# A change to a kernel

A Trainium2 kernel in raw Bass. Each change is traced through the code before it is run; then its result is given, and at the end why.

## The inputs

From the reference program:

~~~python
D_MODEL = 1024
BATCH = 1
SEQ = 512
DEPTH = 2
DEC_BATCH = 8
DEC_SEQ = 1
PAST_LEN = 2048
PAGE_SIZE = 128
N_A = DEPTH // 2
N_B = DEPTH - N_A
MIX_W = D_MODEL
MEM_W = D_MODEL // 4
TOK_W = MIX_W - MEM_W
H_A = 6
DH_A = TOK_W // H_A
H_B = 6
DV_B = TOK_W // H_B
DQK_B = DV_B // 2
H_M = 4
DH_M = MEM_W // H_M
N_MEM = 256
CHUNK = 128
Q_BLOCK = 128
N_GROUPS = 4
EXP_PER_GROUP = 4
N_EXPERTS = N_GROUPS * EXP_PER_GROUP
TOP_K_IN_GROUP = 2
D_EXPERT = D_MODEL // 4
ALPHA = (2.0 * DEPTH) ** 0.25
BETA = (8.0 * DEPTH) ** -0.25
LN_EPS = 1e-5
F32 = jnp.float32
A_SPLITS = (TOK_W, TOK_W, TOK_W, TOK_W, H_A, H_A, MEM_W)
B_SPLITS = (2 * H_B * DQK_B, MEM_W)
KV_SPLITS = (2 * H_B * DQK_B, H_B * DV_B)
A_IN = sum(A_SPLITS)
B_IN = sum(B_SPLITS)
KV_W = sum(KV_SPLITS)
kernel_name = 'yoco_mlstm_diffattn_hmoe_step'
~~~

The reference program's inputs, by name, type and shape:

~~~text
x_prompt: float32 [1, 512, 1024]
x_sample: float32 [8, 1, 1024]
mem_prompt: float32 [1, 256, 1024]
cache_mem_k: float32 [2, 8, 256, 4, 64]
cache_mem_v: float32 [2, 8, 256, 4, 64]
state_mlstm_C: float32 [1, 8, 6, 128, 128]
state_mlstm_n: float32 [1, 8, 6, 128]
state_mlstm_m: float32 [1, 8, 6]
cache_k: float32 [160, 128, 2, 6, 64]
cache_v: float32 [160, 128, 6, 128]
page_table: int32 [8, 16]
w_in_a: float32 [1, 1024, 3340]
b_igate: float32 [1, 6]
b_fgate: float32 [1, 6]
w_in_b: float32 [1, 1024, 1024]
lambda_qk: float32 [1, 4, 64]
subln_g: float32 [1, 128]
w_kv_shared: float32 [1024, 1536]
w_mem_kv: float32 [2, 1024, 512]
w_out: float32 [2, 1024, 1024]
ln_mix_g: float32 [2, 1024]
ln_mix_b: float32 [2, 1024]
ln_ffn_g: float32 [2, 1024]
ln_ffn_b: float32 [2, 1024]
w_group: float32 [2, 1024, 4]
b_group: float32 [2, 4]
w_router: float32 [2, 1024, 16]
b_router: float32 [2, 16]
w_e1: float32 [2, 16, 1024, 256]
w_e3: float32 [2, 16, 1024, 256]
w_e2: float32 [2, 16, 256, 1024]
~~~

## The kernel

This version passes the check below. Parts that the changes do not touch are left out, as marked.

~~~python
from contextlib import ExitStack
import numpy as np
import concourse.bass as bass
import concourse.mybir as mybir
F32 = mybir.dt.float32
I32 = mybir.dt.int32
U32 = mybir.dt.uint32
ALU = mybir.AluOpType
ACT = mybir.ActivationFunctionType
AX = mybir.AxisListType
P = 128
D = 1024
KC = D // P
SEQ = 512
NB = 8
TOK = SEQ + NB
HALF = TOK // 2
PT = SEQ // P
NT = PT + 1
H = 6
HM = 4
DM = 64
NMEM = 256
MT = NMEM // P
TOKW = 768
# ... lines 26 to 45 left out
WRING = 5
PAST = 2048
PAGES = PAST // P
N_PHYS = 160
RING = 4
SLAB = KC * 512
def rows(t):
# ... lines 53 to 58 stand in the diff
        CONSTS[name] = (sum(p.shape[1] for p in parts), a.shape[1])
        parts.append(a.astype(np.float32))
    r, c = np.arange(P)[:, None], np.arange(P)[None, :]
    add("ident", r == c)
    add("ones", np.ones((P, P)))
    add("upper", r <= c)
    add("before", r < c)
# ... lines 66 to 91 left out
        self.sem, self.n = sem, 0
# ... lines 93 to 96 left out
def build(nc, I, O, stop=None):
    ctx = ExitStack()
    with ctx:
        def sb(name, shape, dt=F32, c=ctx):
            return c.enter_context(nc.sbuf_tensor(name, shape, dt))
        def sem(name):
            return ctx.enter_context(nc.semaphore(name))
        C = sb("C", [P, CONST_ARRAY.shape[1]])
        def const(name, r0=0, r1=P, c0=0, c1=None):
            at, n = CONSTS[name]
            return C[r0:r1, at + c0:at + (n if c1 is None else c1)]
        ident = const("ident")
        X = sb("X", [P, NT, D])
        XT = sb("XT", [P, KC, TOK])
        CAT = sb("CAT", [P, KC, TOK])
        MEMKT = sb("MEMKT", [P, 2, MT, NMEM])
        MEMV = sb("MEMV", [P, 2, MT, NMEM])
        MQ = sb("MQ", [P, MT, TOK])
# ... lines 115 to 120 left out
        def at(name, offset, shape, dt=F32):
            return nc.alloc_sbuf_tensor_at(name, shape, dt, offset=base + offset)
        W2 = at("W2", 49152, [P, 4, KC, 256])
        WOUT0 = at("WOUT0", 16384, [P, 2, KC, 512])
        PB = [ctx.enter_context(nc.psum_tensor(f"bank{i}", [P, 512], F32)) for i in range(8)]
        proj_done = sem("proj_done")
        proj_act = sem("proj_act")
        proj_dve = sem("proj_dve")
# ... lines 129 to 139 left out
        def make_units(units):
            for u in units:
                u["n"] = units_done[0]
                units_done[0] += 1
                evac[u["by"]] += 1
                u["emptied"] = evac[u["by"]]
# ... lines 146 to 148 left out
        def quarter_outs(width, dsts, funcs):
            return [(lambda b, j=j: b[32 * j:32 * j + NB, 0:width // 4], dsts[j], funcs[j]) for j in range(4)]
        def natural_unit(slab_n, t, outs, by, col=0, width=512, src=XT):
            r = rows(t)
            return dict(slab=slab_n, m=r, w=width, by=by, quarters=t == PT,
                        lhsT=lambda w, k: src[:, k, t * P:t * P + r],
                        rhs=lambda w, k: w[:, k, col:col + width], outs=outs)
# ... lines 156 to 158 left out
        def sem_a(name):
            lent.append(nc.alloc_semaphore(name))
# ... lines 161 to 227 left out
        def feature_pair(n, c, dst, banks):
            return [dict(slab=n, m=P, w=HALF, by=("act", "dve")[i], bank=banks[i],
                         lhsT=lambda w, k: w[:, k, c * P:(c + 1) * P],
                         rhs=lambda w, k, i=i: XT[:, k, i * HALF:(i + 1) * HALF],
                         outs=[(lambda b: b[:, 0:HALF], dst[:, i * HALF:(i + 1) * HALF], ACT.Copy)]) for i in range(2)]
# ... lines 233 to 235 left out
        def row_units(n, by, outs, banks):
            return [dict(slab=n, m=P, w=256, by=by, bank=banks[t],
                         lhsT=lambda w, k, t=t: XT[:, k, t * P:(t + 1) * P], rhs=lambda w, k: w[:, k, :],
                         outs=[outs(t)]) for t in range(PT)]
# ... lines 240 to 244 left out
        def sample_unit(n, dsts, func, bank):
            return [dict(slab=n, m=NB, w=256, by="act", bank=bank, quarters=True,
                         lhsT=lambda w, k: XT[:, k, SEQ:TOK], rhs=lambda w, k: w[:, k, :],
                         outs=quarter_outs(256, dsts, [func] * 4))]
# ... lines 249 to 252 left out
        def mem_units(c, banks):
            dst = (MKN, MEMV[:, 0, :, :])[c]
            return [dict(slab=W_MEM[c], m=P, w=256, by=("act", "dve")[t], bank=banks[t],
                         lhsT=lambda w, k, t=t: MEMT[:, k, t * P:(t + 1) * P], rhs=lambda w, k: w[:, k, :],
                         outs=[(lambda b: b[:, 0:256], dst[:, t, :], ACT.Copy)]) for t in range(MT)]
# ... lines 258 to 279 left out
        def emptied(u):
# ... lines 281 to 290 left out
        with nc.Block() as block:
            @block.sync
            def _(sp):
# ... lines 294 to 307 left out
                def values_back(s):
                    sp.wait_ge(*emptied((first_vs + after_num[1] + after_num[3])[0 if s == 0 else 1 + 5 * (s - 1)]))
# ... lines 310 to 316 left out
                for c in range(2):
                    sp.dma_start(XT[:, 4 * c:4 * c + 4, :], I["xT"][:, 4 * c:4 * c + 4, :]).then_inc(x_in[c], 16)
# ... lines 319 to 358 left out
                sp.wait_ge(proj_act, evac["act"])
                sp.wait_ge(proj_dve, evac["dve"])
# ... lines 361 to 364 left out
            def _(pe):
                def project(units):
                    for u in units:
                        if u["prev"] is not None:
                            pe.wait_ge(*emptied(u["prev"]))
# ... lines 370 to 375 left out
                                    last = nc.tensor.matmul(PB[u["bank"]][32 * j:32 * j + H, 0:HALF], WG[:, k, H * (j // 2):H * (j // 2) + H],
                                                            XT[:, k, (j % 2) * HALF:(j % 2 + 1) * HALF], start=(k == 0), stop=(k == KC - 1))
# ... lines 378 to 385 left out
                                    last = nc.tensor.matmul(PB[u["bank"]][32 * j:32 * j + NB, 0:64], u["lhsT"](w, k), u["rhs"](w, k)[:, j * 64:(j + 1) * 64],
                                                            start=(k == 0), stop=(k == KC - 1))
                                continue
                            last = nc.tensor.matmul(PB[u["bank"]][:, 0:u["w"]], u["lhsT"](w, k), u["rhs"](w, k),
                                                    start=(k == 0), stop=(k == KC - 1))
                        last.then_inc(proj_done, 1)
                def turned_keys():
                    for t in range(MT):
                        pe.wait_ge(*emptied(after_num[5][t]))
# ... lines 395 to 411 left out
                for h in range(H):
                    if h == 0:
                        for u in first_v[2:3] + first_qk:
                            pe.wait_ge(*emptied(u))
                    else:
                        for u in after_num[h - 1][-4:]:
                            pe.wait_ge(*emptied(u))
# ... lines 419 to 432 left out
                    pe.wait_ge(*emptied(unit_on(h, 4)))
                    pe.wait_ge(*emptied(unit_on(h, 5)))
                    for u in first_v if h < 2 else before_num[2 * (h // 2) - 1]:
                        pe.wait_ge(*emptied(u))
# ... lines 437 to 450 left out
                    pe.wait_ge(*emptied((first_vs + after_num[1] + after_num[3])[(0, 1, 6)[h // 2]]))
                    nc.tensor.transpose(SMALLS[:, 2 * NB:3 * NB], V1[0:NB, PT, h, 0:P], const("ident", 0, NB, 0, NB))
                    pe.wait_ge(*emptied(after_num[2 * (h // 2)][0]))
                    nc.tensor.transpose(SMALLS[:, 3 * NB:4 * NB], SO[0:NB, PT, h * P:(h + 1) * P], const("ident", 0, NB, 0, NB))
# ... lines 455 to 460 left out
                    pe.wait_ge(*emptied(unit_on(h, 6)))
# ... lines 462 to 466 left out
            def _(act):
                link = act_chain.link
                def empty(units):
                    for u in units:
                        if u["by"] == "act":
# ... lines 472 to 474 left out
                            last.then_inc(proj_act, 1)
# ... lines 476 to 497 left out
                for h in range(H):
# ... lines 499 to 506 left out
                    nc.scalar.activation(CN[:, h, :], PB[7][:, 0:P + 1], ACT.Copy, scale=QSCALE).then_inc(cn_out, 1)
# ... lines 508 to 514 left out
                    nc.scalar.activation(CAT[:, h, 0:SEQ], PB[6][:, :], ACT.Copy).then_inc(tokt_out, 1)
                act.wait_ge(mk_done, 1)
                nc.scalar.activation(MEMKT[:, 0, :, :].rearrange("p a n -> p (a n)"), PB[4][:, :], ACT.Copy).then_inc(mk_evac, 1)
            @block.vector
            def _(dve):
# ... lines 520 to 522 left out
                def empty(units):
                    for u in units:
                        if u["by"] == "dve":
                            dve.wait_ge(proj_done, u["n"] + 1)
                            for cut, dst, func in u["outs"]:
                                last = nc.vector.tensor_copy(dst, cut(PB[u["bank"]]))
                            last.then_inc(proj_dve, 1)
# ... lines 530 to 533 left out
                dve.wait_ge(*emptied(gate_unit[0]))
# ... lines 535 to 549 left out
                ttt(SR[:, 1, :], IG[:, SEQ:TOK], SLM[:, 1, :], ALU.subtract).then_inc(gates_c, 1)
# ... lines 551 to 557 left out
                tsc(DG[:, 3 * H * NB:3 * H * NB + H], const("ident", 0, H, 0, H), ROWM[:, SEQ - 1:SEQ], None, ALU.mult).then_inc(gates_b, 1)
# ... lines 559 to 573 left out
                def products(h):
                    if h == 0:
                        dve.wait_ge(norm_in, 16)
                    dve.wait_ge(*emptied((first_qk if h == 0 else after_num[h - 1])[-2]))
# ... lines 578 to 593 left out
                for h in range(H):
# ... lines 595 to 612 left out
                    for u in before_num[2 * (h // 2)]:
                        dve.wait_ge(*emptied(u))
# ... lines 615 to 639 left out
        def memory_attention(l):
            with ExitStack() as st:
# ... lines 642 to 656 left out
                with nc.Block() as block:
# ... lines 658 to 735 left out
                    def _(act):
# ... lines 737 to 743 left out
                        for hh in range(HM):
# ... lines 745 to 747 left out
                            nc.scalar.activation(PMT[:, hh % 2, 1, :], PB[5][:, :], ACT.Copy).then_inc(mt_out, 1)
# ... lines 749 to 751 left out
                            nc.scalar.activation(CAT[head_rows(hh), H + hh // 2, 0:SEQ], PB[6 + hh % 2][head_rows(hh), :],
                                                 ACT.Copy).then_inc(mo_out, 1)
# ... lines 754 to 758 left out
                    def _(dve):
# ... lines 760 to 775 left out
                        def sample_heads():
# ... lines 777 to 787 left out
                            ttt(CAT[:, 0:H, SEQ:TOK], acc, rden, ALU.mult).then_inc(smp_done, 1)
# ... lines 789 to 880 left out
        cat_flat = CAT[:, :, :].rearrange("p k n -> p (k n)")
# ... lines 882 to 904 left out
        def output_and_norm(l):
            with ExitStack() as st:
# ... lines 907 to 914 left out
                with nc.Block() as block:
# ... lines 916 to 974 left out
                    def _(act):
                        for i, t in enumerate(ORDER):
                            deviation_step(nc, act, t, n0 + i, LNS)
                            if i == NT - 1:
                                act.wait_ge(lgt_ready, 2 * l + 1)
                                nc.scalar.activation(LT[:, 0:(PT - 1) * P], PB[2][0:20, 0:(PT - 1) * P], ACT.Copy)
                                nc.scalar.activation(LT[:, SEQ:TOK], PB[2][0:20, 3 * P:3 * P + NB], ACT.Copy).then_inc(lgt_out, 1)
                            transposed_out(nc, act, t, n0 + i)
                        act.wait_ge(lgt_ready, 2 * l + 2)
                        nc.scalar.activation(LT[:, (PT - 1) * P:SEQ], PB[3][0:20, 0:P], ACT.Copy).then_inc(lgt_out, 1)
# ... lines 985 to 1006 left out
        def route(l, R):
# ... lines 1008 to 1012 left out
            with nc.Block() as block:
# ... lines 1014 to 1021 left out
                def _(pe):
# ... lines 1023 to 1033 left out
                    nc.tensor.matmul(PB[4][:, 0:NE], const("ones"), OTH[:, NT, :], start=True, stop=True).then_inc(rk_ready, 1)
                    nc.tensor.matmul(PB[3][:, 0:NT * NE], const("before"), MS[:, 2, :, :].rearrange("p t e -> p (t e)"),
                                     start=True, stop=False)
# ... lines 1037 to 1048 left out
                def _(act):
# ... lines 1050 to 1053 left out
                    if l == 0:
                        for n in range(4):
                            c, t = divmod(n, MT)
                            act.wait_ge(mem1_ready, n + 1)
                            nc.scalar.activation((MKN1, MEMV[:, 1, :, :])[c][:, t, :], PB[(0, 1, 5, 6)[n]][:, 0:256], ACT.Copy).then_inc(mem1_out, 1)
                        act.wait_ge(mem1_ready, 5)
                        nc.scalar.activation(MEMKT[:, 1, :, :].rearrange("p a n -> p (a n)"), PB[7][:, :], ACT.Copy).then_inc(mem1_out, 1)
# ... lines 1061 to 1161 left out
        def experts(l, R):
# ... lines 1163 to 1181 left out
            def on_pe(pe):
                def turn(g):
# ... lines 1184 to 1230 left out
            def on_act(act):
                def rows_in(g):
                    act.dma_start(XG[:, g % 3, :], XS[g * P:(g + 1) * P, :]).then_inc(xg_in[g % 3], 16)
                def turned(g):
# ... lines 1235 to 1237 left out
                    nc.scalar.activation(XGT[:, g % 2, 0:4, :].rearrange("p k n -> p (k n)"), PB[0][:, :], ACT.Copy).then_inc(xgt_out, 1)
                    if g + 3 < NG:
                        rows_in(g + 3)
                def down(g):
# ... lines 1242 to 1244 left out
                    nc.scalar.activation(YB[g % 2][:, 0:512], PB[5][:, :], ACT.Copy).then_inc(y_out, 1)
# ... lines 1246 to 1286 left out
        def extra_tiles(l, R):
# ... lines 1288 to 1333 left out
            def on_act(act):
                def body(k, n):
                    act.wait_ge(ov_t, n + 1)
                    nc.scalar.activation(XOT[:, 0:4, :], PB[0][:, :].rearrange("p (k n) -> p k n", k=4)[:, :, 0:OVR], ACT.Copy).then_inc(ov_tc, 1)
# ... lines 1338 to 1340 left out
                    nc.scalar.activation(YO[:, 0:512], PB[5][0:OVR, :], ACT.Copy).then_inc(ov_yc, 1)
# ... lines 1342 to 1348 left out
                nc.scalar.activation(R["SW2"][0:1, 3, 0:1], R["SW2"][0:1, 3, 0:1], ACT.Copy).then_inc(y_all, 1)
# ... lines 1350 to 1367 left out
        def combination(l, R):
# ... lines 1369 to 1384 left out
            def on_act(act, behind=None):
                def weigh(i):
# ... lines 1387 to 1389 left out
                    nc.scalar.activation(YG[0:r, i, 0, :], YG[0:r, i, 0, :], ACT.Copy, scale=WT2[0:r, 0, t:t + 1]).then_inc(y_weighed, 1)
# ... lines 1391 to 1451 left out
            return dict(sp=on_sp, pool=on_pool, act=on_act, dve=on_dve, first=n0)
        def feed_forward(l):
# ... lines 1454 to 1458 left out
            R = dict(LG=t("LG", [P, NT, 20]), GHV=t("GHV", [P, NT, 4]), T4=t("T4", [P, 2, NT, 4]), O5=t("O5", [P, 2, NT * 20]), M5=t("M5", [P, 2, NT * 5]),
# ... lines 1460 to 1467 left out
        def half_slab(n):
# ... lines 1469 to 1472 left out
            return src[:, :, 0:TOKW].rearrange("p k (a s d) -> s p k a d", a=2, s=3)[n % 4]
# ... lines 1474 to 1484 left out
        Q12 = at("Q12", 81920, [P, H, TOK])
        K12 = at("K12", 94400, [P, H, TOK])
        VN = at("VN", 106880, [P, NT, TOKW])
        QD = at("QD", 122240, [P, H, NB, 32])
        KNEW = at("KNEW", 128384, [P, H, NB])
        VNEW = at("VNEW", 128576, [P, TOKW])
# ... lines 1491 to 1498 left out
        MD = at("MD", 135104, [P, 2, 3, 2])
        EPSC = at("EPSC", 135168, [P, 1])
        JUNK = at("JUNK", 135200, [P, P])
        PGS = at("PGS", 0, [P, 4, 4 * TOKW])
        PW = at("PW", 65536, [P, 2, 2, SEQ])
        PM = at("PM", 65536, [P, 2, PT, NMEM])
# ... lines 1505 to 1515 stand in the diff
        units = []
        def feature_units(n, place, dst):
            return [dict(slab=n, place=place, m=P, w=HALF, by=("act", "dve")[half],
                         lhsT=lambda w, k, j=j: w[:, k, j * P:(j + 1) * P],
                         rhs=lambda w, k, half=half: XT[:, k, half * HALF:(half + 1) * HALF],
                         outs=[(lambda b: b[:, 0:HALF], dst[:, j if n == 3 else 3 * j + n % 4, half * HALF:(half + 1) * HALF], ACT.Copy)])
                    for j in range(2) for half in range(2)]
        def value_unit(t, c):
            if t < PT:
                return natural_unit(7 + c, t, [(lambda b: b[:, 0:256], VN[:, t, c * 256:(c + 1) * 256], ACT.Copy)], "act", width=256)
            return natural_unit(7 + c, PT, quarter_outs(256, [VN[0:NB, PT, c * 256 + j * 64:c * 256 + (j + 1) * 64] for j in range(4)], [ACT.Copy] * 4), "act", width=256)
        Q_AT = [(0, 1), (2, 1), (3, 1)]
        for c in range(3):
            units.append(dict(slab=c, place=Q_AT[c], m=NB, w=256, by="act", quarters=True,
                              lhsT=lambda w, k: XT[:, k, SEQ:TOK], rhs=lambda w, k: w[:, k, :],
                              outs=quarter_outs(256, [QSN[:, (c + 3 * (j // 2)) * P + 64 * (j % 2):(c + 3 * (j // 2)) * P + 64 * (j % 2) + 64] for j in range(4)], [ACT.Copy] * 4)))
        units += [value_unit(PT, c) for c in range(3)]
        TURNED = len(units)
        units.append(dict(by="dve", outs=[(lambda b, f=f, q=q: b[DM * q:DM * q + DM, NB * f:NB * f + NB],
                                           QD[DM * q:DM * q + DM, f, :, 2 * f + q], ACT.Copy) for f in range(H) for q in range(2)]))
# ... lines 1536 to 1541 stand in the diff
        EARLY = len(units)
        units += feature_units(1, (1, 2), Q12)
        PAIR1 = len(units)
        units += feature_units(2, (0, 2), Q12)
        PAIR2 = len(units)
        units += feature_units(3, (1, 3), MQ)
        base_act, base_dve = evac["act"], evac["dve"]
        make_units(units)
# ... lines 1550 to 1556 stand in the diff
        NLOAD = 2 * PAGES + 4 + 2 * PAGES
        POSTS = 4
        items = [("tile", i) for i in range(V0, U0)] + [("unit", i) for i in range(U0, EARLY)]
        late = {n: 1 for n in (0, 1, 2, 3, 5, 7, 9, 11, 16, 18, 20, 21)}
        at_unit = EARLY
        for n in range(len(turns)):
            items.append(("weights", n))
            for step in ("values", None):
                if (step is None) < late.get(n, 0):
                    items.append(("unit", at_unit))
                    at_unit += 1
                if step:
                    items.append(("values", n))
            if n - 18 in range(POSTS):
                items.append(("post", n - 18))
        assert at_unit == nu
        items += [("post", h) for h in range(POSTS, H)]
        for hh in range(HM):
            items += [("mem", hh), ("memv", hh)]
        cost = {"tile": 3.6, "unit": 3.6, "weights": 2.0, "values": 1.4, "post": 2.0, "mem": 3.0, "memv": 3.5}
        stream = [("k", g, p, half) for g in range(2) for p in range(PAGES) for half in range(2)]
        for g in range(2):
            stream += [("v", g, p) for p in range(PAGES)] + [("vown", g), ("pf", g)]
        stream.append(("sq",))
# ... lines 1581 to 1584 left out
        def load_of(piece):
            if piece[0] == "k":
                return piece[1] * PAGES + piece[2]
            if piece[0] in ("cms", "cmv"):
                return 4 * PAGES + 2 * (piece[0] == "cmv") + piece[1]
            return 2 * PAGES + piece[1] * PAGES + piece[2] if piece[0] == "v" else None
        before, now, at_stream, at_softmax, last_at = [], 0.0, 0, 0, 0.0
# ... lines 1592 to 1598 stand in the diff
            while at_stream < len(stream):
# ... lines 1600 to 1606 stand in the diff
                    own_at[piece[1]] = now
                    at_softmax += 1
                else:
                    piece = stream[at_stream]
                    if piece[0] == "v" and at_softmax < 6 * (piece[1] + 1) + (piece[1] == 0):
                        break
                    if piece[0] == "v" and spread(PAGES * piece[1] + piece[2]) > len(before):
                        break
                    if piece[0] == "cms" and items.index(("unit", nu - 1)) + 2 > len(before):
                        break
                    load = load_of(piece)
                    due = max(landing[load] if load is not None else 0.0, last_at + lags.get(piece[0], 0.0))
                    if due > now and (kind != "post" or n < POSTS or stream.index(("pf", 1)) <= at_stream):
                        break
                    at_stream += 1
                    last_at = now + takes[piece[0]]
                    if load is not None and piece[-1 if piece[0] == "k" else 0] in (1, "v"):
                        landing.append(max(landing[-1] + 4.4, now + 6.0))
# ... lines 1625 to 1632 stand in the diff
            units[i]["after"] = on_bank.get(units[i]["bank"])
            on_bank[units[i]["bank"]] = ("unit", i)
        for k, (kind, n) in enumerate(items):
            for piece in before[k]:
                if piece[0] in ("own", "pt"):
                    piece_after[piece] = on_bank.get(3)
                    on_bank[3] = piece
# ... lines 1640 to 1642 left out
            if kind in ("tile", "unit"):
                units[n]["after"] = on_bank.get(units[n]["bank"])
                on_bank[units[n]["bank"]] = ("unit", n)
        plan = []
        for (kind, n), mine in zip(items + [("end", 0)], before):
            for piece in mine:
                load = load_of(piece)
                if load is not None and piece[-1 if piece[0] == "k" else 0] in (1, "v") and load + 4 < NLOAD:
                    plan.append(("page", load + 4))
# ... lines 1652 to 1658 stand in the diff
        for n in range(NLOAD):
            row = list(page_count[-1])
            row[n % 4] += 16 if n >= 4 * PAGES else 64
            page_count.append(row)
        own_out = sem("own_out")
        own_full, sc_out, pg_max, px_ready = (sem(n) for n in ("own_full", "sc_out", "pg_max", "px_ready"))
        ds_ready, dm_ready, de_ready, dw_ready, dt_ready, dt_out, do_ready, do_out = (
# ... lines 1666 to 1681 left out
        with nc.Block() as block:
            @block.sync
            def _(sp):
# ... lines 1685 to 1693 left out
                def load(n):
                    if n >= 4 * PAGES:
                        q, g = divmod(n - 4 * PAGES, 2)
# ... lines 1697 to 1708 left out
                    for j, page in enumerate(ids):
                        sp.dma_start(page_slot(n)[:, j * TOKW:(j + 1) * TOKW], pages[bass.ds(page, 1)].rearrange("a p n -> (a p) n")
                                     ).then_inc(page_in[n % 4], 16)
                for n in range(4):
                    if n == 2:
                        for slab, slot in ((5, 2), (6, 3)):
                            sp.wait_ge(proj_done, units[slot - 1]["n"] + 1)
                            sp.dma_start(half_place(slab, slot), half_slab(slab)).then_inc(half_in[slot], 16)
                    load(n)
                for what, n in plan:
                    if what == "page":
                        load(n)
                    elif what == "half":
                        slab, slot = follows[n]
                        sp.wait_ge(proj_done, units[n]["n"] + 1)
                        sp.dma_start(half_place(slab, slot), half_slab(slab)).then_inc(half_in[slot], 16)
# ... lines 1725 to 1731 left out
            def _(pool):
                combine0["pool"](pool)
                pool.wait_ge(proj_act, evac["act"])
                pool.wait_ge(proj_dve, evac["dve"])
                pool.dma_start(O["k12"], K12[:, :, :]).then_inc(kv_out, 16)
                pool.dma_start(O["v"][0:SEQ, :].rearrange("(t p) d -> p t d", p=P), VN[:, 0:PT, :]).then_inc(kv_out, 16)
                pool.dma_start(O["v"][SEQ:TOK, :], VN[0:NB, PT, :]).then_inc(kv_out, 16)
                pool.wait_ge(kv_out, 48)
            @block.tensor
            def _(pe):
                def page_ready(n):
                    pe.wait_ge(page_in[n % 4], page_count[n + 1][n % 4])
                def piece_k(g, p, half):
                    c, q = divmod(p, 4)
                    f, n = 4 * g + c, g * PAGES + p
                    bank = PB[6 + f % 2]
                    if q == 0 and half == 0:
                        if f == 0:
                            pe.wait_ge(proj_dve, units[TURNED]["emptied"])
                        if f >= 2:
                            pe.wait_ge(sc_out, f - 1)
                    if half == 0:
                        page_ready(n)
                    page = page_slot(n).rearrange("p (j i n) -> p j i n", j=4, i=H)
                    for i in range(3 * half, 3 * half + 3):
                        for j in range(4):
                            last = nc.tensor.matmul(bank[32 * j:32 * j + 32, q * P:(q + 1) * P],
                                                    QD[:, i, 4 * g + j, :], page[:, j, i, :], start=(i == 0), stop=(i == H - 1))
                    if half == 1:
                        last.then_inc(page_used, 1)
                def bank_free(user):
# ... lines 1763 to 1767 left out
                    elif kind == "pt":
                        pe.wait_ge(pt_out, n + 1)
                    elif kind == "post":
                        pe.wait_ge(ot_out, n + 1)
                    else:
                        pe.wait_ge(proj_act if units[n]["by"] == "act" else proj_dve, units[n]["emptied"])
# ... lines 1774 to 1780 stand in the diff
                                                    start=(i == 0), stop=(i == H - 1))
                    last.then_inc(own_full, 1)
                def piece_cms(g):
                    n = 4 * PAGES + g
                    pe.wait_ge(*((pf_out, 2), (sq_sd, 1))[g])
                    pe.wait_ge(qm_ready, 2)
                    page_ready(n)
                    keys = page_slot(n)[:, 0:4 * MT * NMEM].rearrange("p (b m n) -> p b m n", b=4, m=MT)
                    for a in range(MT):
                        for j in range(4):
                            last = nc.tensor.matmul(PB[6 + g][32 * j:32 * j + 32, 0:NMEM], QM[:, a, 4 * g + j, :],
                                                    keys[:, j, a, :], start=(a == 0), stop=(a == MT - 1))
                    last.then_inc(ss_ready, 1)
                def piece_pt(turn):
                    g, c = divmod(turn, 5)
                    if c == 0:
                        pe.wait_ge(px_ready, g + 1)
                    bank_free(piece_after["pt", turn])
                    bank = PB[3]
                    if c < 4:
                        for q in range(4):
                            last = nc.tensor.transpose(bank[:, q * P:(q + 1) * P], PP[:, g, 4 * c + q, :], ident)
                    else:
                        last = nc.tensor.transpose(bank[0:NB, 0:P], PN[:, g, :], ident)
                    last.then_inc(pt_ready, 1)
                def piece_cmt(g):
                    pe.wait_ge(ss_exp, 3 + g)
                    for m in range(MT):
                        last = nc.tensor.transpose(PB[6 + g][:, m * P:(m + 1) * P], PSM[:, g, m * P:(m + 1) * P], ident)
# ... lines 1810 to 1820 left out
                def piece_cmf(g):
                    pe.wait_ge(so_diag, 3 + g)
                    for a in range(MT):
                        last = nc.tensor.matmul(PB[6 + g][:, a * 4:a * 4 + 4], OM[:, g, a * P:(a + 1) * P],
                                                const("group_of"), start=True, stop=True)
                    last.then_inc(sf_ready, 1)
                def piece_v(g, p):
# ... lines 1828 to 1834 left out
                    else:
                        pe.wait_ge(vnew_ready, 1)
                    for c in range(2):
                        for j in range(4):
                            v = page[:, j, c * 384:(c + 1) * 384] if p < PAGES else VNEW[:, c * 384:(c + 1) * 384]
                            weight = PP[:, g, p, 32 * j:32 * j + 32] if p < PAGES else PPO[:, g, 32 * j:32 * j + 32]
# ... lines 1841 to 1843 left out
                def piece_pf(g):
                    pe.wait_ge(po_diag, g + 1)
                    for h in range(H):
                        last = nc.tensor.matmul(PB[6][:, h * 4:h * 4 + 4], OMD[:, h * P:(h + 1) * P], const("group_of"), start=True, stop=True)
                    last.then_inc(pf_ready, 1)
                def piece_sq():
                    pe.wait_ge(sq_ready, 1)
                    nc.tensor.matmul(PB[7][:, 0:H * NB], const("ones"), OS[:, 1, :, :].rearrange("p h b -> p (h b)"), start=True, stop=True).then_inc(sq_sum, 1)
                def samples(k):
                    for kind, *a in before[k]:
# ... lines 1854 to 1868 left out
                            piece_v(*a)
                        elif kind == "vown":
                            piece_v(a[0], PAGES)
                        elif kind == "pf":
                            piece_pf(*a)
                        else:
                            piece_sq()
# ... lines 1876 to 1885 stand in the diff
                        pe.wait_ge(wv_in[u["slab"] - 7], 16)
                    else:
                        pe.wait_ge(half_in[u["place"][0]], 16 * u["place"][1])
                    w = WV[:, u["slab"] - 7, :, :] if u["slab"] >= 7 else W2[:, u["place"][0], :, :]
                    for k in range(KC):
                        if u.get("quarters"):
                            n = u["w"] // 4
                            for j in range(4):
                                last = nc.tensor.matmul(PB[u["bank"]][32 * j:32 * j + u["m"], 0:n], u["lhsT"](w, k), u["rhs"](w, k)[:, j * n:(j + 1) * n],
                                                        start=(k == 0), stop=(k == KC - 1))
                            continue
                        last = nc.tensor.matmul(PB[u["bank"]][0:u["m"], 0:u["w"]], u["lhsT"](w, k), u["rhs"](w, k),
                                                start=(k == 0), stop=(k == KC - 1))
                    last.then_inc(proj_done, 1)
                def scores(n):
                    h, i = turns[n]
                    rr = slice(DM * (h % 2), DM * (h % 2) + DM)
                    if n % 8 == 0:
                        pe.wait_ge(proj_act, act_by((EARLY, PAIR1, PAIR2)[n // 8]))
                        pe.wait_ge(proj_dve, dve_by((EARLY, PAIR1, PAIR2)[n // 8]))
                    if n >= 2:
                        pe.wait_ge(de_ready, n - 1)
                    for m in range(2):
                        f = (m * H + h) // 2
                        last = nc.tensor.matmul(turn_bank(n, m)[:, 0:P * (i + 1)], Q12[rr, f, P * i:P * (i + 1)],
                                                K12[rr, f, 0:P * (i + 1)], start=True, stop=True)
                    last.then_inc(ds_ready, 1)
                def mem_scores(hh):
                    if hh < 2:
                        pe.wait_ge(de_ready, len(turns) - 1 + hh)
                        pe.wait_ge(proj_act, act_by(nu))
                        pe.wait_ge(proj_dve, dve_by(nu))
                    else:
                        pe.wait_ge(mo_out, HM + hh - 1)
                    for t in range(PT):
                        last = nc.tensor.matmul(score_bank(hh, t), MQ[head_rows(hh), hh // 2, t * P:(t + 1) * P],
                                                MEMKT[head_rows(hh), 1, hh // 2, :], start=True, stop=True)
# ... lines 1923 to 1928 left out
                for i in range(V0):
                    unit(i)
                    if i == 4:
                        transpose_tile(nc, pe, ORDER[1], n0 + 1, 1)
                for k in range(U0 - V0):
                    samples(k)
                    t, c = divmod(k, 3)
# ... lines 1936 to 1939 left out
                    unit(V0 + k)
                pe.wait_ge(lam_in, 1)
                nc.tensor.matmul(PB[4][:, 0:2], const("ones", 0, DM), LAM[0:DM, 2:4], start=True, stop=True).then_inc(lam_sum, 1)
                for k, (kind, n) in enumerate(items):
# ... lines 1944 to 1946 left out
                    if kind == "unit":
                        unit(n)
                        if n == EARLY - 1:
                            scores(0)
                            scores(1)
                    elif kind == "weights":
                        h, i = turns[n]
                        pe.wait_ge(dw_ready, n + 1)
                        if n == 0:
                            pe.wait_ge(lam_exp, 1)
                        if n >= 2:
                            pe.wait_ge(do_out, n - 1)
                        for j in range(i + 1):
                            last = nc.tensor.transpose(PB[4 + n % 2][:, j * P:(j + 1) * P], PW[:, n % 2, 0, j * P:(j + 1) * P], ident)
# ... lines 1961 to 1973 left out
                    elif kind == "post":
# ... lines 1975 to 1979 left out
                        for i in range(PT):
                            last = nc.tensor.transpose(post_bank(n)[:, i * P:(i + 1) * P], tokens_of(n)[:, i, :], ident)
# ... lines 1982 to 2002 left out
            def _(act):
                def fill(f):
                    g, c = (f // 4, f % 4) if f < 8 else (f - 8, 4)
                    if c < 4:
                        act.wait_ge(page_used, g * PAGES + 4 * c + 4)
                        nc.scalar.activation(PP[:, g, 4 * c:4 * c + 4, :].rearrange("p q n -> p (q n)"), PB[6 + f % 2][:, :], ACT.Copy).then_inc(sc_out, 1)
                    else:
                        act.wait_ge(own_full, g + 1)
                        nc.scalar.activation(PN[:, g, :], PB[3][:, 0:NB], ACT.Copy).then_inc(own_out, 1)
# ... lines 2012 to 2033 left out
                def unit(i):
                    u = units[i]
                    if u["by"] == "act":
# ... lines 2037 to 2039 left out
                        last.then_inc(proj_act, 1)
# ... lines 2041 to 2067 left out
                act.wait_ge(lam_sum, 1)
                nc.scalar.activation(LAM[:, 4:6], PB[4][:, 0:2], ACT.Exp).then_inc(lam_exp, 1)
                for k, (kind, n) in enumerate(items):
# ... lines 2071 to 2077 left out
                    elif kind == "weights":
# ... lines 2079 to 2082 left out
                        nc.scalar.activation(WT[:, n % 2, 0:i + 1, :].rearrange("p j d -> p (j d)"), PB[4 + n % 2][:, 0:P * (i + 1)],
                                             ACT.Copy).then_inc(dt_out, 1)
# ... lines 2085 to 2097 left out
                    elif kind == "post":
                        act.wait_ge(ot_ready, n + 1)
                        nc.scalar.activation(CAT[:, n, 0:SEQ], post_bank(n)[:, :], ACT.Copy, scale=SMALL[:, 10:11]).then_inc(ot_out, 1)
                    elif kind == "mem":
# ... lines 2102 to 2104 left out
                        nc.scalar.activation(PMT[:, 1, :], PB[5][:, :], ACT.Copy).then_inc(mt_out, 1)
                    elif kind == "memv":
                        act.wait_ge(mo_ready, HM + n + 1)
                        nc.scalar.activation(CAT[head_rows(n), H + n // 2, 0:SEQ], PB[2 * (n % 2)][head_rows(n), :], ACT.Copy).then_inc(mo_out, 1)
                samples(len(items))
            @block.vector
            def _(dve):
# ... lines 2112 to 2124 left out
                def samples(k):
                    for kind, *a in before[k]:
# ... lines 2127 to 2135 left out
                        elif kind == "pt":
                            turn = a[0]
                            g, c = divmod(turn, 5)
                            dve.wait_ge(pt_ready, turn + 1)
# ... lines 2140 to 2143 left out
                            else:
                                nc.vector.tensor_copy(PPO[0:NB, g, :], PB[3][0:NB, 0:P]).then_inc(pt_out, 1)
# ... lines 2146 to 2149 left out
                        elif kind == "cmv":
# ... lines 2151 to 2153 left out
                            nc.vector.scalar_tensor_tensor(OM[:, g, :], PB[6 + g][:, 0:NMEM], SX[:, g, 3:4], const("memdiag"),
# ... lines 2155 to 2160 left out
                        elif kind == "vown":
# ... lines 2162 to 2169 left out
                            for c in range(2):
                                last = nc.vector.scalar_tensor_tensor(OMD[:, c * 384:(c + 1) * 384], PB[6 + c][:, 0:384], SD[:, g, 14:15],
                                                                      const("diffdiag")[:, c * 384:(c + 1) * 384], ALU.mult, ALU.mult)
# ... lines 2173 to 2178 left out
                        elif kind == "sq":
# ... lines 2180 to 2183 left out
                            link(nc.vector.tensor_scalar(CAT[:, 0:H, SEQ:TOK], OS[:, 0, :, :], SMALL[:, 10:11], 1.0 - LAM_INIT, ALU.mult, ALU.mult))
                def unit(i):
                    u = units[i]
                    if u["by"] == "dve":
                        dve.wait_ge(proj_done, u["n"] + 1)
                        for cut, dst, func in u["outs"]:
                            last = nc.vector.tensor_copy(dst, cut(PB[u["bank"]]))
                        last.then_inc(proj_dve, 1)
                def maxima(n):
                    h, i = turns[n]
                    dve.wait_ge(ds_ready, n + 1)
                    for m in range(2):
                        d = turn_bank(n, m)[:, P * i:P * (i + 1)]
                        last = nc.vector.tensor_tensor(d, d, const("future"), ALU.add)
# ... lines 2198 to 2225 left out
                combine0["dve"](dve, lambda: unit(TURNED))
                dve.wait_ge(xn_ready, combine0["first"] + NT)
                nc.vector.tensor_tensor(LAM[0:DM, 2:3], SMALL[0:DM, 11:12], SMALL[0:DM, 12:13], ALU.mult)
                nc.vector.tensor_tensor(LAM[0:DM, 3:4], SMALL[0:DM, 13:14], SMALL[0:DM, 14:15], ALU.mult).then_inc(lam_in, 1)
# ... lines 2230 to 2232 left out
                dve.wait_ge(proj_act, act_by(V0))
                nc.vector.tensor_copy(VNEW[0:NB, :], VN[0:NB, PT, :]).then_inc(vnew_ready, 1)
                dve.wait_ge(lam_exp, 1)
                link(nc.vector.tensor_tensor(LAM[:, 6:7], LAM[:, 5:6], LAM[:, 4:5], ALU.subtract))
                link(nc.vector.tensor_scalar(LAM[:, 0:1], LAM[:, 6:7], -LAM_INIT, None, ALU.add))
                link(nc.vector.scalar_tensor_tensor(LAM[:, 1:2], const("map2"), LAM[:, 0:1], const("map1"), ALU.mult, ALU.add))
                for k, (kind, n) in enumerate(items):
                    if kind != "weights":
# ... lines 2241 to 2250 stand in the diff
                            for hh in range(HM):
                                last = nc.vector.tensor_copy(QM[head_rows(hh), hh // 2, :, hh], MQ[head_rows(hh), hh // 2, SEQ:TOK])
                            last.then_inc(qm_ready, 1)
                        if n == EARLY - 1:
                            maxima(0)
                            maxima(1)
# ... lines 2257 to 2291 left out
                samples(len(items))
# ... lines 2293 to 2321 left out
OUTS = {
    "y": (TOK, D), "k12": (P, H, TOK), "v": (TOK, TOKW),
# ... lines 2324 to 2330 left out
def lay_out(i):
    f = {k: np.asarray(v) for k, v in i.items()}
# ... lines 2333 to 2391 left out
~~~

## The check

Each version is built for the chip and then run in the instruction-level simulator with its race detector on. The run must end, and the outputs must be finite and agree with the reference within bounds. A version can fail by a data race, a semaphore race, a deadlock, NaN or inf, wrong values, a read of memory that it has not written, or a refusal by the build. The simulator fills memory that was never written with NaN and refuses most reads of bytes that still belong to an earlier tile.

## Change 1, to the kernel above

~~~diff
--- before.py
+++ after.py
@@ -53,6 +53,7 @@
     return P if t < PT else NB
 ORDER = [PT] + list(range(PT))
 CONSTS = {}
+PLAN = []
 def _constants():
     parts = []
     def add(name, a):
@@ -1505,11 +1506,12 @@
         WT = at("WT", 73728, [P, 2, PT, P])
         PMT = at("PMT", 73728, [P, MT, SEQ])
         OMD = at("OMD", 77824, [P, TOKW])
-        PPO = at("PPO", 80896, [P, 2, P])
+        PPO = MEMKT[:, 0, 0, :].rearrange("p (g n) -> p g n", g=2)
         PSM = at("PSM", 122240, [P, 2, NMEM])
         PST = at("PST", 124288, [P, 2, MT * P])
         OM = at("OM", 126336, [P, 2, NMEM])
         QSN = cat_flat[0:NB, 0:TOKW]
+        KSN = cat_flat[0:NB, 3328:3328 + TOKW]
         def tokens_of(h):
             return Q12[:, h // 2 + 3 * (h % 2), 0:SEQ].rearrange("p (i d) -> p i d", i=PT)
         PP = CAT[:, :, :].rearrange("p k n -> p (k n)")[:, 0:2 * PAST].rearrange("p (g q n) -> p g q n", g=2, q=PAGES)
@@ -1536,6 +1538,13 @@
         V0 = len(units)
         units += [value_unit(t, c) for t in range(PT) for c in range(3)]
         U0 = len(units)
+        for c in range(3):
+            units.append(dict(slab=4 + c, place=[(1, 1), (2, 2), (3, 2)][c], m=NB, w=256, by="act", quarters=True,
+                              lhsT=lambda w, k: XT[:, k, SEQ:TOK], rhs=lambda w, k: w[:, k, :],
+                              outs=quarter_outs(256, [KSN[:, (c + 3 * (j // 2)) * P + 64 * (j % 2):(c + 3 * (j // 2)) * P + 64 * (j % 2) + 64] for j in range(4)], [ACT.Copy] * 4)))
+        KEYS_TURNED = len(units)
+        units.append(dict(by="dve", outs=[(lambda b: b[:, 0:H * NB], KNEW[:, :, :].rearrange("p f b -> p (f b)"), ACT.Copy)]))
+        K0 = len(units)
         units += feature_units(4, (1, 1), K12) + feature_units(5, (2, 2), K12) + feature_units(6, (3, 2), K12)
         K_ALL = len(units)
         units += feature_units(0, (0, 1), Q12)
@@ -1550,7 +1559,7 @@
         nu = len(units)
         for i, u in enumerate(units):
             u["bank"] = i % 4 if i < EARLY else 3
-        follows = {U0 + 3: (1, 1), EARLY - 1: (2, 0), PAIR1 - 1: (3, 1)}
+        follows = {K0 + 3: (1, 1), EARLY - 1: (2, 0), PAIR1 - 1: (3, 1)}
         act_by = lambda n: base_act + sum(u["by"] == "act" for u in units[:n])
         dve_by = lambda n: base_dve + sum(u["by"] == "dve" for u in units[:n])
         turns = [(2 * s + (j in (1, 2, 5, 6)), (3, 0, 3, 0, 2, 1, 2, 1)[j]) for s in range(3) for j in range(8)]
@@ -1592,7 +1601,9 @@
         landing = [5.0, 5.0, 11.0, 15.0]
         own_at = {}
         def spread(n):
-            turn, half = divmod(5 * n // 4, 2)
+            if n < 6:
+                return 0
+            turn, half = divmod(3 * (n - 6) // 2, 2)
             return items.index((("weights", "values")[half], turn))
         for kind, n in items:
             mine = []
@@ -1600,7 +1611,7 @@
                 piece = softmax[at_softmax] if at_softmax < len(softmax) else None
                 if piece and piece[0] == "own":
                     keys = stream.index(("k", piece[1], PAGES - 1, 1))
-                    due = at_stream > keys and items.index(("unit", K_ALL - 1)) + 2 <= len(before)
+                    due = at_stream > keys and items.index(("unit", KEYS_TURNED)) + 2 <= len(before)
                 elif piece:
                     due = now >= own_at[piece[1] // 5] + 7.0 and sum(p[0] == "pt" for p in mine) < 1
                 if piece and due:
@@ -1625,8 +1636,9 @@
                 mine.append(piece)
                 now += takes[piece[0]]
             before.append(mine)
-            now += cost[kind]
+            now += 1.6 if kind == "unit" and n < K0 else cost[kind]
         assert at_softmax == len(softmax)
+        PLAN.append((items, before))
         before.append(stream[at_stream:])
         on_bank, piece_after = {}, {}
         for i in range(V0):
@@ -1652,7 +1664,7 @@
             if kind == "unit":
                 plan += [("half", n)] if n in follows else []
         plan.append(("out", 0))
-        lam_in, lam_sum, lam_exp, qd_ready, vnew_ready = (sem(n) for n in ("lam_in", "lam_sum", "lam_exp", "qd_ready", "vnew_ready"))
+        lam_in, lam_sum, lam_exp, vnew_ready = (sem(n) for n in ("lam_in", "lam_sum", "lam_exp", "vnew_ready"))
         page_used = sem("page_used")
         page_in = [sem(f"page_in{i}") for i in range(4)]
         page_count = [[0, 0, 0, 0]]
@@ -1774,7 +1786,7 @@
                 def piece_own(g):
                     bank_free(piece_after["own", g])
                     if g == 0:
-                        pe.wait_ge(qd_ready, 1)
+                        pe.wait_ge(proj_dve, units[KEYS_TURNED]["emptied"])
                     for i in range(H):
                         for j in range(4):
                             last = nc.tensor.matmul(PB[3][32 * j:32 * j + 32, 0:NB], QD[:, i, 4 * g + j, :], KNEW[:, i, :],
@@ -1876,10 +1888,11 @@
                 def unit(i):
                     u = units[i]
                     bank_free(u["after"])
-                    if i == TURNED:
-                        pe.wait_ge(proj_act, act_by(3))
+                    if i in (TURNED, KEYS_TURNED):
+                        pe.wait_ge(proj_act, act_by(3 if i == TURNED else KEYS_TURNED))
+                        rows_of = QSN if i == TURNED else KSN
                         for f in range(H):
-                            last = nc.tensor.transpose(PB[u["bank"]][:, NB * f:NB * f + NB], QSN[:, f * P:(f + 1) * P], const("ident", 0, NB, 0, NB))
+                            last = nc.tensor.transpose(PB[u["bank"]][:, NB * f:NB * f + NB], rows_of[:, f * P:(f + 1) * P], const("ident", 0, NB, 0, NB))
                         last.then_inc(proj_done, 1)
                         return
                     if u["slab"] >= 7:
@@ -2241,10 +2254,6 @@
                         samples(k)
                     if kind == "unit":
                         unit(n)
-                        if n == K_ALL - 1:
-                            dve.wait_ge(proj_act, act_by(K_ALL))
-                            dve.wait_ge(proj_dve, dve_by(K_ALL))
-                            nc.vector.tensor_copy(KNEW[:, :, :], K12[:, :, SEQ:TOK]).then_inc(qd_ready, 1)
                         if n == nu - 1:
                             dve.wait_ge(proj_act, act_by(nu))
                             dve.wait_ge(proj_dve, dve_by(nu))
~~~

### Trace

1. Hunks, in order.
   - `PLAN = []`: a module list.
   - `PPO` moves from byte 80896 to `MEMKT[:, 0, 0, :]`. `KSN` is a new alias, `cat_flat[0:NB, 3328:4096]`.
   - Three sample-key units, `KEYS_TURNED` (writes `KNEW`) and `K0` are inserted.
   - `follows` is rekeyed from `U0 + 3` to `K0 + 3`.
   - `spread` changes, so value pages are placed differently.
   - "own" becomes due after `KEYS_TURNED` instead of `K_ALL - 1`.
   - Planner cost is 1.6 for units below `K0`; `PLAN.append` is added.
   - Semaphore `qd_ready` goes; `piece_own` waits on `proj_dve`.
   - PE `unit` handles both turned units.
   - The DVE copy of `K12[:, :, SEQ:TOK]` into `KNEW` is removed.

2. Unit numbering. Three query units (0..2), three values (3..5) and `TURNED` = 6 are printed, so `V0` = 7 if nothing unseen intervenes. Twelve value units give `U0` = 19. Keys are 19, 20, 21, `KEYS_TURNED` = 22, `K0` = 23, `K_ALL` = 35, `EARLY` = 39. Four units are inserted, so `i % 4` of every later early unit stays as it was. Units 19..22 take banks 3, 0, 1, 2. The twelve units after `EARLY` still match the twelve steps of `late`, so `assert at_unit == nu` holds.

3. Are the slabs right? `units.append(dict(slab=4 + c, place=[(1, 1), (2, 2), (3, 2)][c]` uses the same slabs and places as `feature_units(4, (1, 1), K12)` and the two beside it. Unit 19 waits `half_in[1]` at 16, unit 20 `half_in[2]` at 32, unit 21 `half_in[3]` at 32. The second loads of slots 2 and 3 are issued before the plan loop, after units 1 and 2, so no wait depends on a later unit. Slot 1 is reloaded with slab 1 only after unit `K0 + 3` = 26, the last of the four feature units on slab 4. Unit 19 precedes it on PE. Closed.

4. Does `KNEW` hold the same values? A slab has columns (a, d), a in 0..1, d in 0..127. Quarter j covers a = j // 2, half j % 2. It goes to `(c + 3 * (j // 2)) * P + 64 * (j % 2)`, that is f = c + 3a. The removed copy took `K12[:, f, SEQ:TOK]`, written at `3 * j + n % 4`, also f = 3a + c. For c = 2, j = 3: column 5 * 128 + 64 = 704, ending at 768. The transpose of `rows_of[:, f * P:(f + 1) * P]`, [8, 128] with an 8 × 8 identity, gives [128, 8] at columns 8f. Flattened (f b) over 48 columns, it matches `KNEW` [P, H, NB]. Copy is the function on both routes.

5. Synchronisation of the turned unit. PE waits `proj_act` at `act_by(KEYS_TURNED)`, which counts every act unit before 22, the three key units included. Their matmuls stand earlier on PE and ACT takes them in the same order, so the wait can be met. For `TURNED` the count stays `act_by(3)`. PE increments `proj_done` once and returns before touching `u["slab"]`, which this dict lacks. DVE's `unit(n)` waits `u["n"] + 1`, copies one cut and increments `proj_dve`. `TURNED` is taken in `combine0["dve"]`; 22 comes in the item loop, so `emptied` follows DVE order.

6. Is `piece_own` ordered after `KNEW`? `pe.wait_ge(proj_dve, units[KEYS_TURNED]["emptied"])` covers g = 0, and g = 1 follows on PE. The planner admits own only when `items.index(("unit", KEYS_TURNED)) + 2 <= len(before)`: index 12 + 3 = 15, so before item 17 at the earliest. PE has issued unit 22 by then. No printed use of `qd_ready` is left; unseen lines cannot be checked.

7. Why `PPO` had to move: W2 slot 3 is bytes 73728..81919, and the old `PPO` at 80896..81919 lies inside it. Own and its transposes may now precede the slab 6 units, so the old place would overwrite weights. The new view is [P, 256] split as 2 × 128, the same shape. `MEMKT[:, 0]` was written whole from `PB[4][:, :]` in the layer 0 work. Layer 1 reads `MEMKT[head_rows(hh), 1, ...]`, and the page slots hold the cached memory keys, so no printed reader of layer 0 remains. Only rows 0..7 of `PPO` are written in print, while `piece_v` reads all 128; a clearing, or zero rows in `VNEW`, is in lines left out. Stale `MEMKT` rows are finite and were written through `MEMKT` itself.

8. Does `KSN` collide with `PP`? `PP` is flat 0..4095. Columns 3328..4095 are g = 1, q = 10..15. `fill(6)` writes 3072..3583 and `fill(7)` 3584..4095. The key rows must be written and transposed before page 27 is used.
   - Landings start [5, 5, 11, 15] and grow by at least 4.4, so page 27 lands no earlier than 15 + 24 × 4.4 = 120.6.
   - Planner time at unit 22 is 12 × 3.6 + 3 × 1.6 = 48, plus the pieces done.
   - To reach 120.6 with 28 pages, each page would need about 2.6, or 1.3 per half. `takes` is left out.
   - From the unit cost of 1.6 for 32 matmuls of 64 columns, 12 matmuls of 128 columns suggest about 1.2 at most: 48 + 67 = 115, still short.
   - Landings are also held back by `now + 6.0` and by item granularity, so real counts are lower.
   With unit 22 before page 27 on PE, `page_used` at 28 implies the transposes finished: the Trainium skill states that matmuls start and complete in program order.

9. Earlier owners of the CAT tail: ACT writes `KSN` only after `proj_done` of units 19..21, which stand behind all twelve value units and so behind every XT tile of the combination. Later writers are "post" and "memv", long after.

10. Bank 3. Own and pt pieces now fall among the early units. `piece_after` and `units[n]["after"]` are built by walking the same item order; unit 23 on bank 0 is untouched, and unit 27 on bank 3 waits on whichever piece came last. `bank_free` waits for `own_out` or `pt_out`, given by ACT and DVE at the same item, before their own later units. No cycle appears.

11. `spread`: n = 6 gives turn 0; n = 15 gives 27 // 2 = 13, turn 6 "values"; n = 31 gives 37, turn 18 "values", below 24. The old formula gave turn 9 for 15 and turn 19 for 31, so values only move earlier. For n < 6, returning 0 lifts that gate, but `at_softmax < 7` still holds back g = 0. Posts overwrite `PP` from turn 18 on: post 3 covers flat 1560..2071 and touches page 0 of g = 1, whose gate moves to turn 7. Earlier reads help. `OMD` overlies slot 3, but vown follows v page 15, after `EARLY`. PE's wait on score evacuation before the first v lies in lines left out.

12. Weighing. No certain fault was found. The riskiest new access is ACT's write of `KSN` inside `PP` g = 1, closed by the landing times and by PE order behind `page_used`, with `takes` unseen. The `PPO` move answers the earlier own pieces. The forecast is that the version passes.

Verdict before the run: it passes the check (chance of passing: 82 in 100).

### Result

The version passed the check. It also gave the right result on a Trainium2 chip.

## Why change 1 passed

A near version read memory that it had not written, or went out of bounds:

~~~text
RuntimeError: Attempt to read data for sbuf tensor W2_49 (id: 18) accessed memory that's potentially conflicting with
  - PPO_2989 (line 123, 
~~~

From that version to this one:

~~~diff
--- before.py
+++ after.py
@@ -1507,5 +1507,5 @@
         PMT = at("PMT", 73728, [P, MT, SEQ])
         OMD = at("OMD", 77824, [P, TOKW])
-        PPO = at("PPO", 80896, [P, 2, P])
+        PPO = MEMKT[:, 0, 0, :].rearrange("p (g n) -> p g n", g=2)
         PSM = at("PSM", 122240, [P, 2, NMEM])
         PST = at("PST", 124288, [P, 2, MT * P])
~~~

The easiest place to break is `PPO`. `W2` starts at byte 49152 with 8192 bytes per slot, so slot 3 is 73728..81919. The old `at("PPO", 80896, [P, 2, P])` is 80896..81919, the last 1024 bytes of that slot.

The new due test, `items.index(("unit", KEYS_TURNED)) + 2 <= len(before)`, lets own pieces run from item 17. The `feature_units(6, (3, 2), K12)`, units 31..34, still have to read slot 3 then. Previously own waited on `K_ALL - 1`, the last of those readers; that order protected the old address.

The near version keeps the new order and the old address. Its message names a read of `W2_49` conflicting with `PPO_2989`; the reader is likely a slab 6 matmul, since the message names no instruction. The single line that differs, `PPO = MEMKT[:, 0, 0, :]...`, removes the overlap: layer 0's keys have no later reader in print.

The values stay right because the quarters land at `(c + 3 * (j // 2)) * P` and the transposes give the same `KNEW` columns. PE waits on `units[KEYS_TURNED]["emptied"]`. The overlap follows from the code's offsets and is confirmed by the message.

The trace in hindsight. The forecast was right, and step 7 decided it: it found the slot 3 overlap that the near run reports.

Step 10 is false at "unit 23 on bank 0": 23 % 4 is 3, so unit 23 uses bank 3. It is item 16, ahead of the first possible own piece at item 17, so own waits behind it and the conclusion stands. Step 9 is false in counting "post" among the later writers of the tail: the last post ends at flat 5 * 520 + 511 = 3111, short of column 3328, and the first writers there after `KSN` are `fill(6)` and `fill(7)`, which step 8 treats; its conclusion stands too.

Step 8 rested on a guess at `takes`, and step 7 on a left-out clearing of rows 8 and up. Steps 6 and 11 left doubts on unseen lines, a remaining `qd_ready` and the wait before the first v. The pass shows that none of these fails in the simulated run; it does not prove the timing argument of step 8 for other plans. No second fault was named.

To carry over. When a change lets a piece of work run earlier, compute the byte ranges of every buffer that it writes and list which readers of overlapping aliases the old order had kept ahead of it.
